# A change to a kernel

A Trainium2 kernel in raw Bass. Each change is traced through the code before it is run; then its result is given, and at the end why.

## The inputs

From the reference program:

~~~python
D_MODEL = 1024
BATCH = 1
SEQ = 256
DEPTH = 1
MEM_LEN = 256
MEM_HEADS = 4
MEM_HEAD_DIM = D_MODEL // MEM_HEADS
A_HEADS = 8
A_HEAD_DIM = 64
A_WIDTH = A_HEADS * A_HEAD_DIM
MOBA_BLOCK = 256
MOBA_TOPK = 3
B_HEADS = 4
B_QK_DIM = 64
B_V_DIM = 2 * B_QK_DIM
B_QK_WIDTH = B_HEADS * 2 * B_QK_DIM
B_WIDTH = B_HEADS * B_V_DIM
MIX_WIDTH = A_WIDTH + B_WIDTH
IN_WIDTH = 3 * A_WIDTH + 2 * B_QK_WIDTH + B_WIDTH
IN_SPLITS = [A_WIDTH, 2 * A_WIDTH, 3 * A_WIDTH, 3 * A_WIDTH + B_QK_WIDTH, 3 * A_WIDTH + 2 * B_QK_WIDTH]
N_ATT_HEADS = A_HEADS + B_HEADS
REL_BUCKETS = 32
REL_MAX_DIST = 128
D_FF = -(-8 * D_MODEL // (3 * 256)) * 256
Q_BLOCK = 128
EPS = 1e-6
NEG_INF = -1e30
CTX_LEN = 256
GRID_W = 64
HG_HEADS = 4
HG_DK = 128
HG_DV = 128
HG_KEY_WIDTH = HG_HEADS * HG_DK
HG_WIDTH = HG_HEADS * HG_DV
HG_CHUNK = 16
CM_CHUNK = 128
CM_GROUPS = 4
CM_WIDTH = 512
CM_GROUP_DIM = CM_WIDTH // CM_GROUPS
ROWS_PER_CHUNK = CM_CHUNK // GRID_W
N_EXPERTS = 64
TOP_K = 8
TOPK_GROUPS = 4
def setup_inputs(seed=0):
    out = dict(first_inputs(seed))
    for name, value in second_inputs(seed + 1).items():
        if name != "x":
            out[name + "_2"] = value
    return out
def setup_inputs(seed=0):
    import zlib
    import numpy as np
    out = dict(_drawn_inputs(seed))
    spreads = {}
    factors = {'cross_norm_g': 6.343,
     'mem_norm_g': 5.256,
     'ctx_2': 5.607,
     'c_ctx_2': 4.809,
     'g_post_ffn_2': 3.995,
     'lb_logits_2': 5.882,
     'g_hgrn_out_2': 2.806,
     'cm_ln_b_2': 4.539}
    for name, (base, spread) in spreads.items():
        noise = np.random.default_rng([zlib.crc32(name.encode()), seed]).standard_normal(out[name].shape)
        drawn = base * np.exp(spread * noise) if base else spread * noise
        out[name] = jnp.asarray(drawn.astype(out[name].dtype))
    for name, factor in factors.items():
        out[name] = (out[name] * factor).astype(out[name].dtype)
    return out
~~~

## The kernel

This version passes the check below. Parts that the changes do not touch are left out, as marked.

~~~python
import math
from contextlib import ExitStack
import concourse.bass as bass
from concourse import mybir
import numpy as np
F32 = mybir.dt.float32
I32 = mybir.dt.int32
F32R = mybir.dt.float32r
ALU = mybir.AluOpType
ACT = mybir.ActivationFunctionType
AX_X = mybir.AxisListType.X
P = 128
EPS = 1e-6
NEG_INF = -1e30
LOCAL_LEVELS = 4
SCAN_CHUNK = 16
REL_BUCKETS, REL_MAX_DIST = 32, 128
LAMBDA_INIT = 0.8 - 0.6 * math.exp(-0.3 * 0)
ROUTED_SCALE = 2.5
TOP_K, TOPK_GROUPS, N_GROUPS = 8, 4, 8
SLOTS = 64
TESTED_MAX = 1 << 12
class Count:
    def __init__(self, sem):
        self.sem, self.value = sem, 0
class Done:
    def __init__(self, count, value, loop):
        self.count, self.value, self.loop = count, value, loop
class Before:
    done = None
class Both:
    def __init__(self, *moments):
        self.moments = []
        for m in moments:
            self.moments += m.moments if isinstance(m, Both) else [m]
def flat(moments):
    return [m for m in Both(*moments).moments if m is not None]
class Loop:
    def __init__(self, n):
        self.n, self.start, self.step = n, {}, {}
class Branch:
    def __init__(self, value, limit, start):
        self.value, self.limit, self.start, self.queues, self.skipped = value, limit, start, {}, {}
def flat_queue(queue, engine=None):
    for entry in queue:
        if isinstance(entry, Branch):
            yield from flat_queue(entry.queues[engine], engine)
        else:
            yield entry
class Program:
    def __init__(self, nc, ctx):
        self.nc, self.ctx = nc, ctx
        self.counts, self.carried, self.loop, self.branches = [], [], None, []
        self.queues = {e: [] for e in ("sync", "scalar", "vector", "gpsimd", "tensor")}
        self.engine_count = {e: self.count(f"done_{e}") for e in self.queues}
    def count(self, name):
        self.counts.append(Count(self.ctx.enter_context(self.nc.semaphore(name))))
        return self.counts[-1]
    def put(self, engine, fn, after=(), count=None, by=1):
        count = count or self.engine_count[engine]
        if self.loop is not None:
            assert count in self.loop.start, "made before the loop"
        count.value += by
        self.queue_of(engine).append((fn, flat(after), count, by))
        return Done(count, count.value, self.loop)
    def queue_of(self, engine):
        if self.branches:
            return self.branches[-1].queues[engine]
        return self.queues[engine] if self.loop is None else self.loop.queues[engine]
    def when(self, value, limit):
        branch = Branch(value, limit, {c: c.value for c in self.counts})
        for e in self.queues:
            branch.queues[e] = []
        self.branches.append(branch)
    def otherwise(self):
        branch = self.branches.pop()
        for e, q in branch.queues.items():
            if q:
                branch.skipped[e] = [(c, branch.start[c], c.value - branch.start[c]) for c in {x[2] for x in flat_queue(q, e)}]
                self.queue_of(e).append(branch)
    def pe(self, fn, *after):
        return self.put("tensor", fn, after)
    def dve(self, fn, *after):
        return self.put("vector", fn, after)
    def act(self, fn, *after):
        return self.put("scalar", fn, after)
    def pool(self, fn, *after):
        return self.put("gpsimd", fn, after)
    def dma(self, engine, fn, count, *after):
        return self.put(engine, fn, after, count, 16)
    def begin(self, n):
        self.loop = Loop(n)
        self.loop.queues = {e: [] for e in self.queues}
        self.loop.start = {c: c.value for c in self.counts}
        self.loop.carried = []
        for table in self.carried:
            for key, old in table.items():
                before = Before()
                table[key] = Both(old, before)
                self.loop.carried.append((table, key, old, before, table[key]))
    def end(self):
        loop, self.loop = self.loop, None
        for c, start in loop.start.items():
            loop.step[c] = c.value - start
            c.value = start + loop.n * loop.step[c]
        for table, key, old, before, entry in loop.carried:
            if table[key] is entry:
                table[key] = old
            else:
                before.done = table[key]
        for e, q in loop.queues.items():
            if q:
                self.queues[e].append(loop)
    def emit(self, block):
        for name, put_body in (("sync", block.sync), ("scalar", block.scalar), ("vector", block.vector),
                               ("gpsimd", block.gpsimd), ("tensor", block.tensor)):
            def body(eng, name=name):
                self.emit_straight(eng, name, self.queues[name], {}, None)
            put_body(body)
    def emit_straight(self, eng, name, queue, reached, tested):
        for entry in queue:
            if isinstance(entry, Loop):
                self.emit_loop(eng, name, entry, reached)
            elif isinstance(entry, Branch):
                self.emit_branch(eng, name, entry, None, tested, lambda value: self.emit_straight(
                    eng, name, entry.queues[name], dict(reached), value))
            else:
                fn, after, count, by = entry
                for a in after:
                    self.wait(eng, a, reached)
                fn(eng, None).then_inc(count.sem, by)
    def emit_branch(self, eng, name, branch, loop, tested, body, i=None):
        value = tested if tested is not None else eng.value_load(branch.value(i), min_val=0, max_val=TESTED_MAX)
        with eng.If(value > branch.limit):
            body(value)
        with eng.Else():
            for c, start, step in branch.skipped[name]:
                eng.wait_ge(c.sem, start if loop is None else start + i * loop.step[c])
                eng.nop().then_inc(c.sem, step)
    def wait(self, eng, a, reached):
        v = a.value if a.loop is None else a.value + (a.loop.n - 1) * a.loop.step[a.count]
        if reached.get(a.count, 0) < v:
            reached[a.count] = v
            eng.wait_ge(a.count.sem, v)
    def emit_loop(self, eng, name, loop, reached):
        queue = loop.queues[name]
        for _, after, _, _ in flat_queue(queue, name):
            for a in after:
                if isinstance(a, Done) and a.loop is not loop:
                    self.wait(eng, a, reached)
        with eng.Fori(0, loop.n) as i:
            self.emit_body(eng, name, loop, queue, i, None)
    def emit_body(self, eng, name, loop, queue, i, tested):
        for entry in queue:
            if isinstance(entry, Branch):
                self.emit_branch(eng, name, entry, loop, tested, lambda value: self.emit_body(
                    eng, name, loop, entry.queues[name], i, value), i)
# ... lines 158 to 160 left out
            for a in after:
                if isinstance(a, Before):
                    if a.done is None:
                        continue
                    for d in flat([a.done]):
                        if isinstance(d, Done) and d.loop is loop:
                            need[d.count] = max(need.get(d.count, 1), d.value - loop.step[d.count])
                            assert d.value > loop.step[d.count], "has to have counted before the loop"
                elif a.loop is loop:
                    need[a.count] = max(need.get(a.count, 1), a.value)
            for c, v in need.items():
                eng.wait_ge(c.sem, v + i * loop.step[c])
            fn(eng, i).then_inc(count.sem, by)
def bucket_of(dist):
    exact = REL_BUCKETS // 2
    if dist < exact:
        return dist
    large = exact + int(math.log(dist / exact) / math.log(REL_MAX_DIST / exact) * (REL_BUCKETS - exact) + 1e-9)
    return min(large, REL_BUCKETS - 1)
def bucket_rows(seq):
    rows = np.zeros((REL_BUCKETS + 1, 2 * seq), np.float32)
    for n in range(2 * seq):
        dist = seq - 1 - n
        rows[bucket_of(dist) if dist >= 0 else REL_BUCKETS, n] = 1.0
    return rows
# ... lines 186 to 201 left out
def pair_masks():
    fwd = np.zeros((P, LOCAL_LEVELS, P), np.float32)
    s, t = np.meshgrid(np.arange(P), np.arange(P), indexing="ij")
    fwd[:, 0] = (s // SCAN_CHUNK == t // SCAN_CHUNK) & (s <= t)
    for level in range(1, LOCAL_LEVELS):
        size = SCAN_CHUNK << level
        fwd[:, level] = (s // size == t // size) & (s % size < size // 2) & (t % size >= size // 2)
    return np.concatenate([fwd, fwd[::-1, :, ::-1]], 1)
MASK_GT, MASK_LE, MASK_LT, MASK_GE, MASK_ALL = range(2 * LOCAL_LEVELS, 2 * LOCAL_LEVELS + 5)
def build_program(nc, a, out, scratch_bias):
    with ExitStack() as ctx:
        queue_program(nc, ctx, a, out, scratch_bias)
def queue_program(nc, ctx, a, out, scratch_bias):
    prog = Program(nc, ctx)
    pe, dve, act, pool = prog.pe, prog.dve, prog.act, prog.pool
    def sb(name, *shape, dtype=F32):
        return ctx.enter_context(nc.sbuf_tensor(name, list(shape), dtype))
    _, SEQ, D = a["x"].shape
    NT = SEQ // P
    KD = D // P
    UNIT = 512
    A_HEADS, A_DIM = 8, 64
    B_HEADS, B_V = 4, 128
    A_W = A_HEADS * A_DIM
    B_W = B_HEADS * B_V
    MAPS = A_HEADS + 2 * B_HEADS
    M_HEADS, M_DIM = 4, D // 4
    D_FF = a["w_gate"].shape[2]
    GW = 512
    GH = 4
    N_EXP = a["w_expert_gu_2"].shape[1]
    D_EXP = a["w_expert_down_2"].shape[2]
    IN2 = a["w_in_2"].shape[2]
    bank = [ctx.enter_context(nc.psum_tensor(f"bank{b}", [P, 512], F32)) for b in range(8)]
    bank_read = {b: None for b in range(8)}
    ident = sb("ident", P, P)
# ... lines 238 to 241 left out
    prog.carried = [bank_read, slot_used, hidden_read]
# ... lines 243 to 252 left out
    small = sb("small", P, 256)
# ... lines 254 to 256 left out
    out_count = prog.count("out_stored")
    def region(at, *shape):
        size = int(np.prod(shape))
        view = work[:, at:at + size]
        names = "abcd"[:len(shape)]
        sizes = {n: x for n, x in zip(names[1:], shape[1:])}
        return view if len(shape) == 1 else view.rearrange(f"p ({' '.join(names)}) -> p {' '.join(names)}", **sizes)
    def rounded(name, base, at, *shape):
        return nc.alloc_sbuf_tensor_at(name, [P, *shape], F32R, offset=base + 4 * at)
    def everything():
        return Both(*[Done(c, c.value, None) for c in prog.engine_count.values()])
    def load(dst, src, *after, engine="scalar", count=None):
        return prog.dma(engine, lambda e, i: e.dma_start(dst, src), count or prog.count(f"load_{len(prog.counts)}"),
                        *after)
    for engine in ("scalar", "vector", "gpsimd", "tensor"):
        prog.put(engine, lambda e, i: e.nop(), by=64)
    stack, at = {}, 0
# ... lines 274 to 278 left out
        flat = v.rearrange("a b -> (a b)") if len(v.shape) == 2 else v
# ... lines 280 to 292 left out
    bank_read[4] = gains
    junk_written = {0: None}
    prog.carried.append(junk_written)
    def sum_squares(src, total, scale, *after):
        width = src.shape[-1]
        junk_written[0] = act(lambda e, i: e.activation(junk[:, 0:width], src, ACT.Square, scale=scale,
                                                        accum_out=total), junk_written[0], *after)
        return junk_written[0]
    def rstd_of(name, sums, scale, n, *after):
        mean = pool(lambda e, i: e.tensor_scalar(sums, sums, scale, EPS, ALU.mult, ALU.add), powers, *after)
        return pool(lambda e, i: e.tensor_tensor(sums, sums, half_neg[:, 0:n], ALU.pow), mean)
    def transposed(src, n_blocks, banks, evacuate, *after):
        moments = []
        jobs = [(t, k0) for t in range(NT) for k0 in range(0, n_blocks, 4)]
        for n, (t, k0) in enumerate(jobs):
            b = banks[n % len(banks)]
            width = min(4, n_blocks - k0)
            def run(e, i, t=t, k0=k0, b=b, width=width):
                for k in range(width):
                    last = e.transpose(bank[b][:, k * P:(k + 1) * P], src(t, k0 + k), ident[:, :])
                return last
            waits = [x[t] if isinstance(x, list) else x for x in after]
            done = pe(run, bank_read[b], *waits)
            moments.append(evacuate(b, t, k0, width, done))
            bank_read[b] = moments[-1]
        return moments[-1]
    def halved(high, low, src, *after):
        h = act(lambda e, i: e.activation(high, src, ACT.Copy), *after)
        return dve(lambda e, i: e.tensor_tensor(low, src, high.bitcast(F32), ALU.subtract), h)
    def wide(b, width):
        return bank[b][:, 0:width * P].rearrange("p (k t) -> p k t", t=P)
# ... lines 324 to 331 left out
        def evacuate(b, t, k0, width, done):
            out_ap = dst[:, k0:k0 + width, t * P:(t + 1) * P]
            g = gain[:, k0:k0 + width].unsqueeze(2).to_broadcast([P, width, P])
            m = dve(lambda e, i: e.tensor_tensor(out_ap, wide(b, width), g, ALU.mult), done, n_free, gains)
            if shift is None:
                return m
            s = shift[:, k0:k0 + width].unsqueeze(2).to_broadcast([P, width, P])
            return dve(lambda e, i: e.tensor_tensor(out_ap, out_ap, s, ALU.add), m)
# ... lines 340 to 346 left out
                def start(e, i, part=part):
                    place, view = sources(j if i is None else 2 * i + (first + s))[part]
                    return e.dma_start(place(slots[s]), view)
# ... lines 350 to 352 left out
                def run(e, i, t=t, b=b):
                    for k in range(kd):
                        mm = e.matmul(bank[b][:, :], left[:, k, t * P:(t + 1) * P], slots[s][:, k, :],
                                      start=(k == 0), stop=(k == kd - 1))
                    return mm
# ... lines 358 to 370 left out
    def columns(w, n0=0, width=UNIT):
        view = w.rearrange("(k p) n -> p k n", p=P)
        kd = view.shape[1]
        return lambda j: [(lambda slot: slot[:, 0:kd, 0:width], view[:, :, bass.ds(n0 + j * UNIT, width)])]
# ... lines 375 to 392 left out
            def j(i):
                return 2 * i + (first + s)
# ... lines 395 to 408 left out
                def run(e, i, who=who):
                    if who == 0:
                        e.matmul(bank[6][:, :], ones[:, :], ada_acc[:, 0, :], start=True, stop=True)
                    for c in range(UNIT // P):
                        mm = e.matmul(bank[7][:, 4 * who + c:4 * who + c + 1], ada_acc[:, who, c * P:(c + 1) * P],
                                      ones[:, 0:1], start=True, stop=True)
                    return mm
# ... lines 416 to 429 left out
    def to_proj(j, t, b, done):
        last["proj"] = act(lambda e, i: e.activation(proj[:, t, bass.ds(j(i) * UNIT, UNIT)], bank[b][:, :], ACT.Copy),
                           done)
        return last["proj"]
# ... lines 434 to 438 left out
    table = sb("table", REL_BUCKETS + 1, n_heads)
# ... lines 440 to 448 left out
    bank_read[4] = bias_out
# ... lines 450 to 458 left out
    turn = 0
    for n in range(0, 2 * KD, 2):
        b = 4 + (n // 2) % 4
        def run(e, i, n=n, b=b):
            for m in range(2):
                for t in range(NT):
                    last_ = e.transpose(bank[b][:, (2 * m + t) * P:(2 * m + t + 1) * P],
                                        proj[:, t, sources[n + m]:sources[n + m] + P], ident[:, :])
            return last_
        done = pe(run, bank_read[b], proj_ready)
# ... lines 469 to 485 left out
        def run(e, i, m=m, b=b, lo=lo, head=head):
            q, k = qk_t[lo:lo + 64, m // 2, :], qk_t[lo:lo + 64, KD + m // 2, :]
            e.matmul(bank[b][:, 0:3 * P], mirror[:, :], bias[:, head, :], start=True, stop=False, skip_group_check=True)
            e.matmul(bank[b][:, 0:SEQ], q[:, P:SEQ], k, start=False, stop=False, skip_group_check=True)
            return e.matmul(bank[b][:, SEQ:SEQ + P], q[:, 0:P], k[:, 0:P], start=False, stop=True,
                            skip_group_check=True)
        done = pe(run, bank_read[b], qk_act, qk_dve, bias_landed, mirror_landed)
# ... lines 493 to 499 left out
        bank_read[b] = exp_done[m]
# ... lines 501 to 526 left out
        def run(e, i, m=m, b=b):
            for c in range(3):
                last_ = e.transpose(bank[b][:, c * P:(c + 1) * P], scores[:, m, c * P:(c + 1) * P], ident[:, :])
            return last_
        done = pe(run, bank_read[b], exp_done[m] if h < A_HEADS else combined)
# ... lines 532 to 542 left out
            def run(e, i, t=t, h0=h0, hn=hn, dv=dv, v0=v0, b=b):
                for h in range(hn):
                    o = bank[b][:, h * dv:(h + 1) * dv]
                    blocks = [(2, 0)] if t == 0 else [(0, 0), (1, 1)]
                    for c, key_tile in blocks:
                        last_ = e.matmul(o, p_t[:, h0 + h, c, :], proj[:, key_tile, v0 + h * dv:v0 + (h + 1) * dv],
                                         start=(c == blocks[0][0]), stop=(c == blocks[-1][0]))
                return last_
# ... lines 551 to 577 left out
    def gained(dst, gain, free, ready):
        def evacuate(b, t, k0, width, done):
            out_ap = dst[:, k0:k0 + width, t * P:(t + 1) * P]
            if gain is None:
                return act(lambda e, i: e.activation(out_ap, wide(b, width), ACT.Copy), done, free)
            g = gain[:, k0:k0 + width].unsqueeze(2).to_broadcast([P, width, P])
            return dve(lambda e, i: e.tensor_tensor(out_ap, wide(b, width), g, ALU.mult), done, free, ready)
        return evacuate
# ... lines 586 to 588 left out
    def add_to_x(j, t, b, done):
        def run(e, i):
            part = x_res[:, t, bass.ds(j(i) * UNIT, UNIT)]
            return e.tensor_tensor(part, part, bank[b][:, :], ALU.add)
        last["x"] = dve(run, done)
        return last["x"]
    def pe_so_far():
        c = prog.engine_count["tensor"]
        return Done(c, c.value, None)
# ... lines 598 to 605 left out
    queries = region(6144, NT, D)
    def copy_to(dst, key, *after):
        def evacuate(j, t, b, done):
            last[key] = act(lambda e, i: e.activation(dst[:, t, bass.ds(j(i) * UNIT, UNIT)], bank[b][:, :], ACT.Copy),
                            done, *after)
            return last[key]
        return evacuate
# ... lines 613 to 628 left out
        def run(e, i, h=h):
            for t in range(NT):
                for k in range(2):
                    last_ = e.matmul(bank[4 + h][:, t * SEQ:(t + 1) * SEQ], qc_t[:, 2 * h + k, t * P:(t + 1) * P],
                                     kc_t[:, 2 * h + k, :], start=(k == 0), stop=(k == 1))
            return last_
        done = pe(run, bank_read[4 + h], kt_ready, qt_ready)
# ... lines 636 to 647 left out
        def run(e, i, h=h):
            for c in range(2):
                for t in range(NT):
                    last_ = e.transpose(bank[4 + h][:, c * SEQ + t * P:c * SEQ + (t + 1) * P],
                                        c_probs[:, h, t, c * P:(c + 1) * P], ident[:, :])
            return last_
        done = pe(run, bank_read[4 + h])
# ... lines 655 to 657 left out
    for t in range(NT):
        for pair in range(2):
            b = 2 * pair + t
            def run(e, i, t=t, pair=pair, b=b):
                for g in range(2):
                    h = 2 * pair + g
                    for c in range(2):
                        last_ = e.matmul(bank[b][:, g * M_DIM:(g + 1) * M_DIM], cp_t[:, h, c, t * P:(t + 1) * P],
                                         values[:, c, h * M_DIM:(h + 1) * M_DIM], start=(c == 0), stop=(c == 1))
                return last_
# ... lines 668 to 681 left out
    KF = D_FF // P
    HALF = UNIT // 2
    hidden = [region(19968 + s * NT * HALF, NT, HALF) for s in range(2)]
    hidden_t = region(14336, KF, SEQ)
    gate_v = a["w_gate"][0].rearrange("(k p) n -> p k n", p=P)
    up_v = a["w_up"][0].rearrange("(k p) n -> p k n", p=P)
    def gate_up(j):
        return [(lambda slot: slot[:, :, 0:HALF], gate_v[:, :, bass.ds(j * HALF, HALF)]),
                (lambda slot: slot[:, :, HALF:UNIT], up_v[:, :, bass.ds(j * HALF, HALF)])]
# ... lines 691 to 698 left out
            def run(e, i):
                for k in range(2):
                    for tt in range(NT):
                        last_ = e.transpose(bank[tb][:, k * SEQ + tt * P:k * SEQ + (tt + 1) * P],
                                            hidden[s][:, tt, k * P:(k + 1) * P], ident[:, :])
                return last_
# ... lines 705 to 711 left out
    linear(6, gate_up, act_t, f_ready, glu, side=ada_side(6, False))
# ... lines 713 to 725 left out
                def run(e, i, t=t, b=b, kd=kd, r0=r0, s=s):
                    for k in range(kd):
                        last_ = e.matmul(bank[b][:, :], hidden_t[:, r0 + k, t * P:(t + 1) * P], slots[s][:, k, :],
                                         start=(r0 + k == 0), stop=(r0 + k == KF - 1))
                    return last_
# ... lines 731 to 762 left out
    def modulated(which, scale_cols, gain):
        g = dve(lambda e, i: e.scalar_tensor_tensor(mod_gain[:, which, :], scale_cols, 1.0, cols[:, gain],
                                                    ALU.add, ALU.mult), last["ada"])
        return mod_gain[:, which, :], g
# ... lines 767 to 775 left out
    def gates(z, lf, omb, lbv, ready):
        s1 = act(lambda e, i: e.activation(lf, z, ACT.Sigmoid), ready)
        s2 = act(lambda e, i: e.activation(z, z, ACT.Sigmoid, scale=-1.0), s1)
        f1 = dve(lambda e, i: e.tensor_tensor(lf, lf, omb, ALU.mult), s1, lb_ready)
        f2 = dve(lambda e, i: e.tensor_tensor(lf, lf, lbv, ALU.add), f1)
        lf_ready = act(lambda e, i: e.activation(lf, lf, ACT.Ln), f2)
        k_ready = dve(lambda e, i: e.tensor_tensor(z, z, omb, ALU.mult), s2)
        return lf_ready, k_ready
# ... lines 784 to 793 left out
            def run(e, i, d=d, t=t, b=b, strict=strict):
                own = lf_c[:, t, d * GW:(d + 1) * GW]
                other = lf_c[:, 1 - t, d * GW:(d + 1) * GW]
                crossing = t == d
                mm = e.matmul(bank[b][:, :], strict, own, start=True, stop=not crossing)
                if crossing:
                    mm = e.matmul(bank[b][:, :], masks[:, MASK_ALL, :], other, start=False, stop=True)
                return mm
# ... lines 802 to 809 left out
        def run(e, i, d=d, b=b):
            for h in range(GH):
                for t in range(NT):
                    mm = e.matmul(bank[b][:, h * P:(h + 1) * P], kw[:, t, d * GW + h * P:d * GW + (h + 1) * P],
                                  pc[:, t, 2 * GW + h * P:2 * GW + (h + 1) * P], start=(t == 0), stop=(t == NT - 1))
            return mm
        done = pe(run, bank_read[b], kw_ready)
# ... lines 817 to 824 left out
    def to_p2(j, t, b, done):
        last["p2"] = act(lambda e, i: e.activation(p2[:, bass.ds(j(i), 1), t, :], bank[b][:, :].unsqueeze(1), ACT.Copy),
                         done, before_lat)
        return last["p2"]
# ... lines 829 to 848 left out
    turned = pe_so_far()
# ... lines 850 to 864 left out
            def run(e, i, b=b, hs=hs, d=d, near=near, far=far, first_mask=first_mask, second_mask=second_mask):
                e.matmul(bank[b][:, 0:2 * P], lf[:, d, near, hs],
                         masks[:, first_mask:second_mask + 1, :].rearrange("p m t -> p (m t)"), start=True, stop=True)
                e.matmul(bank[b][:, 2 * P:3 * P], lf[:, d, far, hs], masks[:, second_mask, :], start=True, stop=True)
                e.matmul(bank[b][:, 3 * P:4 * P], lf[:, d, far, hs], masks[:, second_mask, :], start=True, stop=False)
                return e.matmul(bank[b][:, 3 * P:4 * P], lf[:, d, near, hs], masks[:, MASK_ALL, :], start=False,
                                stop=True)
# ... lines 872 to 903 left out
                def run(e, i, b=b, t=t, level=level):
                    for h in range(GH):
                        keys_ = key0[:, t, h, :] if level == 0 else factors[:, t, h, level, :]
                        mm = e.matmul(bank[b][:, h * P:(h + 1) * P], keys_, factors[:, t, h, level, :],
                                      start=True, stop=True)
                    return mm
# ... lines 910 to 926 left out
        def run(e, i, d=d):
            for h in range(GH):
                mm = e.matmul(bank[4 + d][:, h * P:(h + 1) * P], edge[d][:, h, 0, :], edge[d][:, h, 2, :],
                              start=True, stop=True)
            return mm
        done = pe(run, bank_read[4 + d], edge_ready)
# ... lines 933 to 938 left out
        def run(e, i, t=t):
            for h in range(GH):
                o, hs = bank[t][:, h * P:(h + 1) * P], slice(h * P, (h + 1) * P)
                e.matmul(o, inside[:, t, h, :], value[:, t, hs], start=True, stop=False)
                e.matmul(o, across[:, 1 - t, h, :], value[:, 1 - t, hs], start=False, stop=False)
                for d in range(2):
                    mm = e.matmul(o, edge[d][:, h, 1 if d == t else 3, :], states[:, d, hs], start=False, stop=(d == 1))
            return mm
        done = pe(run, bank_read[t], inside_ready, across_ready, states_ready)
# ... lines 948 to 968 left out
    def run(e, i):
        for g in range(4):
            mm = e.transpose(bank[6][:, g * P:(g + 1) * P], ws[:, g, :], ident[:, :])
        return mm
    done = pe(run, bank_read[6], ws_landed)
# ... lines 974 to 987 left out
        def run(e, i, t=t, v=v):
            for g in range(4):
                mm = e.matmul(bank[2 + t][:, g * P:(g + 1) * P], ws_t[:, g, :], v[:, g * P:(g + 1) * P], start=True,
                              stop=True)
            return mm
        done = pe(run, bank_read[2 + t], s7, ws_ready)
# ... lines 994 to 1009 left out
                def run(e, i, s=s, t=t, half=half, b=b, left=left):
                    for k in range(4):
                        mm = e.matmul(bank[b][:, :], left[:, k, t * P:(t + 1) * P],
                                      wide_slot[s][:, k, half * UNIT:(half + 1) * UNIT], start=(k == 0), stop=(k == 3))
                    return mm
# ... lines 1015 to 1032 left out
    def gated_rows(which, name, *after):
        landed = load(row_g[:, :], a[name][0].partition_broadcast(P), *after)
        return dve(lambda e, i: e.tensor_tensor(mod_rows[:, which, :], mod_rows[:, which, :], row_g[:, :], ALU.mult),
                   landed)
# ... lines 1037 to 1045 left out
    gain, gain_ready = modulated(2, mod_cols[:, 4, :], stack["g_pre_ffn_2"])
    h2_ready = norm_t(x_res, act_t, gain, Both(act_t_free, gain_ready), x5_ready, shift=mod_cols[:, 3, :], col=12)
    w_router = region(20480, KD, N_EXP)
    router_landed = load(w_router, a["w_router_2"][0].rearrange("(k p) n -> p k n", p=P), y2_free)
# ... lines 1050 to 1059 left out
    GE = N_EXP // N_GROUPS
    for t in range(NT):
# ... lines 1062 to 1069 left out
        def run(e, i, t=t, b=b):
            for k in range(KD):
                mm = e.matmul(bank[b][:, 0:N_EXP], act_t[:, k, t * P:(t + 1) * P], w_router[:, k, :], start=(k == 0),
                              stop=(k == KD - 1))
            return mm
        done = pe(run, bank_read[b], h2_ready, router_landed)
# ... lines 1076 to 1081 left out
        mine = grp.unsqueeze(2).to_broadcast([P, N_GROUPS, N_GROUPS])
        others = grp.unsqueeze(1).to_broadcast([P, N_GROUPS, N_GROUPS])
        c1 = dve(lambda e, i, cmp_=cmp_, mine=mine, others=others: e.tensor_tensor(cmp_, others, mine, ALU.is_gt), c)
        c2 = dve(lambda e, i, eq=eq, mine=mine, others=others: e.tensor_tensor(eq, others, mine, ALU.is_equal), c)
        c2 = dve(lambda e, i, eq=eq: e.tensor_tensor(eq, eq, lower[:, :, :], ALU.mult), c2, lower_ready)
        c1 = dve(lambda e, i, cmp_=cmp_, eq=eq: e.tensor_tensor(cmp_, cmp_, eq, ALU.add), c1, c2)
# ... lines 1088 to 1105 left out
    expert_place = spare[:, 320:320 + NT * N_EXP].rearrange("p (t e) -> p t e", t=NT)
    slot_index = spare[:, 448:448 + SEQ]
    earlier = region(23552, P)
    most = sb("most", 1, N_EXP // 2, dtype=I32)
    earlier_landed = load(earlier, a["decay_masks"][:, MASK_LT, :], stage_9)
    index_landed = load(slot_index, a["slot_index"].partition_broadcast(P), stage_9)
    def run(e, i):
        e.matmul(bank[2][:, 0:N_EXP], earlier, chosen[:, 0, :], start=True, stop=True)
        e.matmul(bank[2][:, N_EXP:2 * N_EXP], earlier, chosen[:, 1, :], start=True, stop=False)
        e.matmul(bank[2][:, N_EXP:2 * N_EXP], ones[:, :], chosen[:, 0, :], start=False, stop=True)
        e.matmul(bank[2][:, 2 * N_EXP:3 * N_EXP], ones[:, :], chosen[:, 0, :], start=True, stop=False)
        return e.matmul(bank[2][:, 2 * N_EXP:3 * N_EXP], ones[:, :], chosen[:, 1, :], start=False, stop=True)
    counted = pe(run, picked, bank_read[2], earlier_landed)
    p1 = dve(lambda e, i: e.tensor_scalar(expert_place, chosen, -2.0 * SEQ, 2.0 * SEQ, ALU.mult, ALU.add), picked)
    placed = dve(lambda e, i: e.tensor_tensor(expert_place, expert_place, bank[2][:, 0:NT * N_EXP].rearrange(
        "p (t e) -> p t e", t=NT), ALU.add), p1, counted)
    pair_counts = bank[2][0:1, 2 * N_EXP:3 * N_EXP].rearrange("p (n two) -> p n two", two=2)
    most_ready = bank_read[2] = dve(lambda e, i: e.tensor_reduce(most[:, :], pair_counts, AX_X, ALU.max), counted)
    token_rows = rounded("token_rows", normed_base, 0, NT, D)
    rows_low = rounded("rows_low", work_base, 0, NT, D)
    def evacuate(b, t, k0, width, done):
        return halved(token_rows[:, t, k0 * P:(k0 + width) * P], rows_low[:, t, k0 * P:(k0 + width) * P],
                      bank[b][:, 0:width * P], done, h2_ready, routed)
    rows_ready = transposed(lambda t, k: act_t[:, k, t * P:(t + 1) * P], KD, [4, 5, 6, 7], evacuate, h2_ready)
    gu = [region(8192, 2 * KD, UNIT), weights[:, :, :]]
    down = [region(16384, 4, D), side_slot[:, :, :].rearrange("p k n -> p (k n)").rearrange("p (k n) -> p k n", k=4)]
    gathered = [mem_t[:, :, s * P:(s + 1) * P] for s in range(2)]
    exp_hidden = [region(20992 + s * D_EXP, D_EXP) for s in range(2)]
    exp_hidden_t = [region(21504 + s * D_EXP, D_EXP) for s in range(2)]
    token_of = [rounded(f"token_of{s}", work_base, 23040 + s * SEQ, NT, P) for s in range(2)]
    pick = [rounded(f"pick{n}", work_base, at, NT, 2, SLOTS) for n, at in enumerate((22528, 22784, 25600))]
    slot_weight = [small[:, 208 + n:209 + n] for n in range(2)]
    result = [rounded(f"result{s}", work_base, 23552 + s * D, D) for s in range(2)]
    result_low = [rounded(f"result_low{s}", work_base, 2048 + s * D, D) for s in range(2)]
    gu_count = [prog.count(f"expert_gu{s}_landed") for s in range(2)]
    down_count = [prog.count(f"expert_down{s}_landed") for s in range(2)]
    exp_used, exp_ready = {}, {}
    prog.carried += [exp_used, exp_ready]
    stage_10 = Both(placed, most_ready, everything())
    for s in range(2):
        for name in ("gathered", "hidden", "hidden_t", "result", "pick", "weight"):
            exp_used[name, s] = exp_ready[name, s] = stage_10
        exp_ready["gu", s] = exp_ready["down", s] = None
        exp_ready["token_of", s] = stage_10
    exp_used["pick", 2] = exp_ready["pick", 2] = stage_10
    exp_used["gu", 0] = exp_used["down", 0] = merge_over
    exp_used["gu", 1] = slot_used[1]
    exp_used["down", 1] = merge_over
    def load_pair(s, pair):
        gu_v = a["w_expert_gu_2"][0].rearrange("(n two) (k p) c -> n p (two k) c", two=2, p=P)
        down_v = a["w_expert_down_2"][0].rearrange("(n two) (k p) c -> n p (two k) c", two=2, p=P)
        def of(v, i):
            return v[bass.ds(pair(i), 1)].rearrange("n p k c -> p (n k) c")
        exp_ready["gu", s] = prog.dma("sync", lambda e, i: e.dma_start(gu[s], of(gu_v, i)), gu_count[s], exp_used["gu", s])
        exp_ready["down", s] = prog.dma("sync", lambda e, i: e.dma_start(down[s], of(down_v, i)), down_count[s],
                                    exp_used["down", s])
    def select(n, pair, block):
        wanted = slot_index[:, block * SLOTS:(block + 1) * SLOTS].unsqueeze(1).unsqueeze(1).to_broadcast(
            [P, NT, 2, SLOTS])
        def over_slots(v, i):
            return v[:, :, bass.ds(2 * pair(i), 2)].unsqueeze(3).to_broadcast([P, NT, 2, SLOTS])
        exp_ready["pick", n] = dve(lambda e, i: e.tensor_tensor(pick[n][:, :, :, :], wanted, over_slots(expert_place, i), ALU.is_equal),
                               placed, index_landed, exp_used["pick", n])
    def gather(n, s, banks):
        halves = []
        for part in range(2):
            def run(e, i, part=part):
                for k in range(4):
                    cs = slice((4 * part + k) * P, (4 * part + k + 1) * P)
                    for t in range(NT):
                        chosen_slots = pick[n][:, t, :, :].rearrange("p e s -> p (e s)")
                        e.matmul(bank[banks[part]][:, k * P:(k + 1) * P], token_rows[:, t, cs],
                                 chosen_slots, start=(t == 0), stop=False)
                        mm = e.matmul(bank[banks[part]][:, k * P:(k + 1) * P], rows_low[:, t, cs],
                                      chosen_slots, start=False, stop=(t == NT - 1))
                return mm
            exp_used["pick", n] = pe(run, exp_ready["pick", n], rows_ready, bank_read[banks[part]])
            dst = gathered[s][:, 4 * part:4 * part + 4, :]
            src = bank[banks[part]][:, :].rearrange("p (k n) -> p k n", n=P)
            if part == 0:
                m = act(lambda e, i, dst=dst, src=src: e.activation(dst, src, ACT.Copy), exp_used["pick", n],
                        exp_used["gathered", s])
            else:
                m = dve(lambda e, i, dst=dst, src=src: e.tensor_copy(dst, src), exp_used["pick", n], exp_used["gathered", s])
            bank_read[banks[part]] = m
            halves.append(m)
        exp_ready["gathered", s] = Both(*halves)
    def gate_up(s, n, m, pair, banks):
        def run(e, i):
            for t in range(NT):
                mm = e.matmul(bank[banks[1]][:, 0:2], pick[m][:, t, :, :].rearrange("p e s -> p (e s)").bitcast(F32),
                              route[:, t, bass.ds(2 * pair(i), 2)], start=(t == 0), stop=(t == NT - 1))
            return mm
        done = exp_used["pick", m] = pe(run, exp_ready["pick", m], routed, bank_read[banks[1]])
        parts = []
        for x in range(2):
            own = slice(x * SLOTS, (x + 1) * SLOTS)
            parts.append(dve(lambda e, i, own=own, x=x: e.tensor_copy(slot_weight[n][own, :],
                                                                      bank[banks[1]][own, x:x + 1]),
                             done, exp_used["weight", n]))
        bank_read[banks[1]] = exp_ready["weight", n] = Both(*parts)
        def run(e, i):
            for k in range(KD):
                for x in range(2):
                    mm = e.matmul(bank[banks[0]][x * SLOTS:(x + 1) * SLOTS, :],
                                  gathered[s][:, k, x * SLOTS:(x + 1) * SLOTS], gu[s][:, x * KD + k, :],
                                  start=(k == 0), stop=(k == KD - 1))
            return mm
        done = exp_used["gathered", s] = exp_used["gu", s] = pe(run, exp_ready["gathered", s], exp_ready["gu", s], bank_read[banks[0]])
        g = act(lambda e, i: e.activation(exp_hidden[n], bank[banks[0]][:, 0:D_EXP], ACT.Silu), done, exp_used["hidden", n])
        bank_read[banks[0]] = exp_ready["hidden", n] = exp_used["weight", n] = dve(
            lambda e, i: e.scalar_tensor_tensor(exp_hidden[n], exp_hidden[n], slot_weight[n],
                                                bank[banks[0]][:, D_EXP:2 * D_EXP], ALU.mult, ALU.mult),
            g, exp_ready["weight", n])
    def turn(n, m, banks):
        def run(e, i):
            for t in range(NT):
                e.transpose(bank[banks[1]][:, D_EXP + t * P:D_EXP + (t + 1) * P],
                            pick[m][:, t, :, :].rearrange("p e s -> p (e s)").bitcast(F32), ident[:, :])
            for k in range(2):
                mm = e.transpose(bank[banks[1]][:, k * P:(k + 1) * P], exp_hidden[n][:, k * P:(k + 1) * P], ident[:, :])
            return mm
        done = exp_used["hidden", n] = exp_used["pick", m] = pe(run, exp_ready["hidden", n], exp_ready["pick", m],
                                                                bank_read[banks[1]])
        turned = act(lambda e, i: e.activation(exp_hidden_t[n][:, 0:D_EXP], bank[banks[1]][:, 0:D_EXP], ACT.Copy),
                     done, exp_used["hidden_t", n])
        exp_ready["hidden_t", n] = turned
        exp_ready["token_of", n] = act(lambda e, i: e.activation(
            token_of[n][:, :, :], bank[banks[1]][:, D_EXP:2 * D_EXP].rearrange("p (t q) -> p t q", t=NT), ACT.Copy),
            done, exp_used["hidden_t", n])
        bank_read[banks[1]] = Both(turned, exp_ready["token_of", n])
    def project(s, n, banks):
        halves = []
        for half in range(2):
            def run(e, i, half=half):
                for k in range(2):
                    for x in range(2):
                        mm = e.matmul(bank[banks[half]][x * SLOTS:(x + 1) * SLOTS, :],
                                      exp_hidden_t[n][:, k * P + x * SLOTS:k * P + (x + 1) * SLOTS],
                                      down[s][:, 2 * x + k, half * UNIT:(half + 1) * UNIT], start=(k == 0),
                                      stop=(k == 1))
                return mm
            done = pe(run, exp_ready["hidden_t", n], exp_ready["down", s], bank_read[banks[half]])
            cs = slice(half * UNIT, (half + 1) * UNIT)
            m = halved(result[n][:, cs], result_low[n][:, cs], bank[banks[half]][:, :], done, exp_used["result", n])
            bank_read[banks[half]] = m
            halves.append(m)
        exp_used["down", s] = done
        exp_ready["result", n] = Both(*halves)
    def scatter(n, last_one=False):
        def run(e, i):
            for t in range(NT):
                for half in range(2):
                    cs = slice(half * UNIT, (half + 1) * UNIT)
                    e.matmul(bank[2 * t + half][:, :], token_of[n][:, t, :], result[n][:, cs], start=False,
                             stop=False, skip_group_check=True)
                    mm = e.matmul(bank[2 * t + half][:, :], token_of[n][:, t, :], result_low[n][:, cs], start=False,
                                  stop=last_one, skip_group_check=True)
            return mm
        exp_used["hidden_t", n] = exp_used["result", n] = pe(run, exp_ready["result", n], exp_ready["token_of", n])
        return exp_used["result", n]
    def pair_steps(s, pair, first=False, final=False):
        o = 1 - s
        banks, others = ((6, 7), (4, 5)) if s == 0 else ((4, 5), (6, 7))
        following = lambda i: pair(i) + 1
        if not first and not final:
            load_pair(o, following)
        gate_up(s, s, s, pair, banks)
        if not final:
            select(o, following, 0)
        if not first:
            scatter(o)
        turn(s, s, banks)
        if not final:
            gather(o, o, others)
        project(s, s, banks)
        for rounds in ((1,), (2, 3)):
            prog.when(lambda i: most[0:1, bass.ds(pair(i), 1)], rounds[0] * SLOTS)
            for block in rounds:
                select(2, pair, block)
                gather(2, s, banks)
                gate_up(s, o, 2, pair, banks)
                turn(o, 2, banks)
                project(s, o, banks)
                scatter(o)
        for rounds in range(2):
            prog.otherwise()
    shared_gu = region(2048, KD, UNIT)
    shared_down = region(6144, 2, D)
    shared_landed = [load(shared_gu, a["w_shared_gu_2"][0].rearrange("(k p) n -> p k n", p=P), merge_over,
                          engine="sync"),
                     load(shared_down, a["w_shared_down_2"][0].rearrange("(k p) n -> p k n", p=P), merge_over,
                          engine="sync")]
    load_pair(0, lambda i: 0)
    load_pair(1, lambda i: 1)
    shared_act = region(24576, NT, D_EXP)
    shared_t = region(25088, 2, SEQ)
    for t in range(NT):
        b = 4 + t
        def run(e, i, t=t, b=b):
            for k in range(KD):
                mm = e.matmul(bank[b][:, :], act_t[:, k, t * P:(t + 1) * P], shared_gu[:, k, :],
                              start=(k == 0), stop=(k == KD - 1))
            return mm
        done = pe(run, shared_landed[0], bank_read[b], h2_ready)
        g = act(lambda e, i, t=t, b=b: e.activation(shared_act[:, t, :], bank[b][:, 0:D_EXP], ACT.Silu), done,
                stage_9)
        u = bank_read[b] = dve(lambda e, i, t=t, b=b: e.tensor_tensor(
            shared_act[:, t, :], shared_act[:, t, :], bank[b][:, D_EXP:2 * D_EXP], ALU.mult), g)
    def run(e, i):
        for k in range(2):
            for t in range(NT):
                mm = e.transpose(bank[6][:, k * SEQ + t * P:k * SEQ + (t + 1) * P],
                                 shared_act[:, t, k * P:(k + 1) * P], ident[:, :])
        return mm
    done = pe(run, u, bank_read[6])
    shared_turned = bank_read[6] = act(lambda e, i: e.activation(
        shared_t, bank[6][:, :].rearrange("p (k t) -> p k t", k=2), ACT.Copy), done, stage_9)
    select(0, lambda i: 0, 0)
    gather(0, 0, (6, 7))
    def run(e, i):
        for t in range(NT):
            for half in range(2):
                for k in range(2):
                    mm = e.matmul(bank[2 * t + half][:, :], shared_t[:, k, t * P:(t + 1) * P],
                                  shared_down[:, k, half * UNIT:(half + 1) * UNIT], start=(k == 0), stop=False,
                                  skip_group_check=True)
        return mm
    shared_done = pe(run, shared_turned, shared_landed[1], bank_read[0], bank_read[1], bank_read[2], bank_read[3])
    for s in range(2):
        exp_used["result", s] = Both(exp_used["result", s], shared_done)
    N_PAIRS = N_EXP // 2
    pair_steps(0, lambda i: 0, first=True)
# ... lines 1339 to 1342 left out
    pair_steps(1, lambda i: N_PAIRS - 1, final=True)
    experts_done = scatter(1, last_one=True)
    totals = small[:, 204:208].rearrange("p (t h) -> p t h", t=NT)
    y3 = normed
    for t in range(NT):
# ... lines 1348 to 1358 left out
    prog.put("sync", lambda e, i: e.nop(), [stored])
    with nc.Block() as block:
        prog.emit(block)
def kernel(**inputs):
    import concourse.bacc as bacc
    from concourse.bass_utils import run_bass_kernel_spmd
    arrays = {name: np.ascontiguousarray(value) for name, value in inputs.items()}
    seq = arrays["x"].shape[1]
    arrays["ident"] = np.eye(P, dtype=np.float32)
    arrays["mirror"] = np.eye(P, dtype=np.float32)[::-1].copy()
    arrays["bucket_rows"] = bucket_rows(seq)
# ... lines 1370 to 1373 left out
    views = {name: nc.dram_tensor(f"in_{name}", value.shape, F32, kind="ExternalInput").ap()
             for name, value in arrays.items()}
    out = nc.dram_tensor("out", list(arrays["x"].shape), F32, kind="ExternalOutput").ap()
    scratch_bias = nc.dram_tensor("scratch_bias", [12, 2 * seq], F32, kind="Internal").ap()
    build_program(nc, views, out, scratch_bias)
    results = run_bass_kernel_spmd(nc, [{f"in_{name}": value for name, value in arrays.items()}], core_ids=[0])
    return results.results[0]["out"]
~~~

## The check

Each version is built for the chip and then run in the instruction-level simulator with its race detector on. The run must end, and the outputs must be finite and agree with the reference within bounds. A version can fail by a data race, a semaphore race, a deadlock, NaN or inf, wrong values, a read of memory that it has not written, or a refusal by the build. The simulator fills memory that was never written with NaN and refuses most reads of bytes that still belong to an earlier tile.

## Change 1, to the kernel above

~~~diff
--- before.py
+++ after.py
@@ -69,11 +69,16 @@
         return self.queues[engine] if self.loop is None else self.loop.queues[engine]
     def when(self, value, limit):
         branch = Branch(value, limit, {c: c.value for c in self.counts})
+        branch.before = [dict(table) for table in self.carried]
         for e in self.queues:
             branch.queues[e] = []
         self.branches.append(branch)
     def otherwise(self):
         branch = self.branches.pop()
+        for table, before in zip(self.carried, branch.before):
+            for key, old in before.items():
+                if table[key] is not old:
+                    table[key] = Both(*flat([old, table[key]]))
         for e, q in branch.queues.items():
             if q:
                 branch.skipped[e] = [(c, branch.start[c], c.value - branch.start[c]) for c in {x[2] for x in flat_queue(q, e)}]
@@ -108,6 +113,7 @@
                 table[key] = old
             else:
                 before.done = table[key]
+                table[key] = Both(*[m for m in flat([table[key]]) if not isinstance(m, Before)])
         for e, q in loop.queues.items():
             if q:
                 self.queues[e].append(loop)
@@ -1130,11 +1136,11 @@
     gu = [region(8192, 2 * KD, UNIT), weights[:, :, :]]
     down = [region(16384, 4, D), side_slot[:, :, :].rearrange("p k n -> p (k n)").rearrange("p (k n) -> p k n", k=4)]
     gathered = [mem_t[:, :, s * P:(s + 1) * P] for s in range(2)]
-    exp_hidden = [region(20992 + s * D_EXP, D_EXP) for s in range(2)]
+    exp_hidden = [region(at, D_EXP) for at in (20992, 21248, 25856)]
     exp_hidden_t = [region(21504 + s * D_EXP, D_EXP) for s in range(2)]
     token_of = [rounded(f"token_of{s}", work_base, 23040 + s * SEQ, NT, P) for s in range(2)]
     pick = [rounded(f"pick{n}", work_base, at, NT, 2, SLOTS) for n, at in enumerate((22528, 22784, 25600))]
-    slot_weight = [small[:, 208 + n:209 + n] for n in range(2)]
+    slot_weight = [small[:, 208 + n:209 + n] for n in range(3)]
     result = [rounded(f"result{s}", work_base, 23552 + s * D, D) for s in range(2)]
     result_low = [rounded(f"result_low{s}", work_base, 2048 + s * D, D) for s in range(2)]
     gu_count = [prog.count(f"expert_gu{s}_landed") for s in range(2)]
@@ -1147,7 +1153,8 @@
             exp_used[name, s] = exp_ready[name, s] = stage_10
         exp_ready["gu", s] = exp_ready["down", s] = None
         exp_ready["token_of", s] = stage_10
-    exp_used["pick", 2] = exp_ready["pick", 2] = stage_10
+    for name in ("pick", "hidden", "weight"):
+        exp_used[name, 2] = exp_ready[name, 2] = stage_10
     exp_used["gu", 0] = exp_used["down", 0] = merge_over
     exp_used["gu", 1] = slot_used[1]
     exp_used["down", 1] = merge_over
@@ -1217,23 +1224,23 @@
             lambda e, i: e.scalar_tensor_tensor(exp_hidden[n], exp_hidden[n], slot_weight[n],
                                                 bank[banks[0]][:, D_EXP:2 * D_EXP], ALU.mult, ALU.mult),
             g, exp_ready["weight", n])
-    def turn(n, m, banks):
+    def turn(h, n, m, b):
         def run(e, i):
             for t in range(NT):
-                e.transpose(bank[banks[1]][:, D_EXP + t * P:D_EXP + (t + 1) * P],
+                e.transpose(bank[b][:, D_EXP + t * P:D_EXP + (t + 1) * P],
                             pick[m][:, t, :, :].rearrange("p e s -> p (e s)").bitcast(F32), ident[:, :])
             for k in range(2):
-                mm = e.transpose(bank[banks[1]][:, k * P:(k + 1) * P], exp_hidden[n][:, k * P:(k + 1) * P], ident[:, :])
+                mm = e.transpose(bank[b][:, k * P:(k + 1) * P], exp_hidden[h][:, k * P:(k + 1) * P], ident[:, :])
             return mm
-        done = exp_used["hidden", n] = exp_used["pick", m] = pe(run, exp_ready["hidden", n], exp_ready["pick", m],
-                                                                bank_read[banks[1]])
-        turned = act(lambda e, i: e.activation(exp_hidden_t[n][:, 0:D_EXP], bank[banks[1]][:, 0:D_EXP], ACT.Copy),
+        done = exp_used["hidden", h] = exp_used["pick", m] = pe(run, exp_ready["hidden", h], exp_ready["pick", m],
+                                                                bank_read[b])
+        turned = act(lambda e, i: e.activation(exp_hidden_t[n][:, 0:D_EXP], bank[b][:, 0:D_EXP], ACT.Copy),
                      done, exp_used["hidden_t", n])
         exp_ready["hidden_t", n] = turned
         exp_ready["token_of", n] = act(lambda e, i: e.activation(
-            token_of[n][:, :, :], bank[banks[1]][:, D_EXP:2 * D_EXP].rearrange("p (t q) -> p t q", t=NT), ACT.Copy),
+            token_of[n][:, :, :], bank[b][:, D_EXP:2 * D_EXP].rearrange("p (t q) -> p t q", t=NT), ACT.Copy),
             done, exp_used["hidden_t", n])
-        bank_read[banks[1]] = Both(turned, exp_ready["token_of", n])
+        bank_read[b] = Both(turned, exp_ready["token_of", n])
     def project(s, n, banks):
         halves = []
         for half in range(2):
@@ -1270,26 +1277,35 @@
         following = lambda i: pair(i) + 1
         if not first and not final:
             load_pair(o, following)
+        fuller = lambda i: most[0:1, bass.ds(pair(i), 1)]
         gate_up(s, s, s, pair, banks)
+        prog.when(fuller, SLOTS)
+        select(2, pair, 1)
+        gather(2, s, others)
+        gate_up(s, 2, 2, pair, others)
+        prog.otherwise()
         if not final:
             select(o, following, 0)
         if not first:
             scatter(o)
-        turn(s, s, banks)
+        turn(s, s, s, banks[1])
         if not final:
             gather(o, o, others)
         project(s, s, banks)
-        for rounds in ((1,), (2, 3)):
-            prog.when(lambda i: most[0:1, bass.ds(pair(i), 1)], rounds[0] * SLOTS)
-            for block in rounds:
-                select(2, pair, block)
-                gather(2, s, banks)
-                gate_up(s, o, 2, pair, banks)
-                turn(o, 2, banks)
-                project(s, o, banks)
-                scatter(o)
-        for rounds in range(2):
-            prog.otherwise()
+        prog.when(fuller, SLOTS)
+        turn(2, o, 2, others[1])
+        project(s, o, banks)
+        scatter(o)
+        prog.when(fuller, 2 * SLOTS)
+        for block in range(2, SEQ // SLOTS):
+            select(2, pair, block)
+            gather(2, s, banks)
+            gate_up(s, 2, 2, pair, banks)
+            turn(2, o, 2, banks[1])
+            project(s, o, banks)
+            scatter(o)
+        prog.otherwise()
+        prog.otherwise()
     shared_gu = region(2048, KD, UNIT)
     shared_down = region(6144, 2, D)
     shared_landed = [load(shared_gu, a["w_shared_gu_2"][0].rearrange("(k p) n -> p k n", p=P), merge_over,
~~~

### Trace

1. The diff, hunk by hunk.
 - `when`/`otherwise`: snapshots each carried table, then merges old and new moments at the branch's end.
 - `end`: strips `Before` from entries that changed inside the loop.
 - `exp_hidden`: a third slot at work columns 25856 to 26112.
 - `slot_weight`: a third column, `small[:, 210:211]`.
 - `exp_used`/`exp_ready`: initial entries for `hidden` and `weight`, slot 2.
 - `turn(h, n, m, b)`: separates the hidden slot from the output slot and takes one bank.
 - `pair_steps`: block 1's select, gather and gate_up move into an early branch on banks `others`. A later branch turns, projects and scatters block 1, with blocks 2 and 3 nested in it.

2. Does the merge leave an object that a wait cannot handle? Inside the loop a table entry is `Both(old, before)`, so a merge carries that `Before` along. In `emit_body`, `isinstance(a, Before)` is tested first, and inside `before.done` only entries with `isinstance(d, Done) and d.loop is loop` count, so a `Before` that contains itself is skipped. After the loop, `wait` would read `a.loop` on a `Before`, which has no such attribute. The new line in `end` removes those, and unchanged keys are restored by `table[key] = old`. `before.done` is set ahead of the strip. That closes it.

3. Do counts stay equal on taken and skipped paths? A skipped engine waits for `start` of its own count and adds `step` with one nop. Branch 1 puts work on vector (select, evacuation), tensor and scalar; branch 2 on the same three. The nested branch is popped first and appended to its parent's queue. The parent's `step` is `c.value - branch.start[c]`, which includes the nested amount. With the value at 65 to 128, the parent runs and the nested Else adds its share once `start` plus, in the loop, `i * loop.step[c]` is reached. At 64 or less the parent's Else adds everything. Each count is raised only by its own engine, and the nop waits for all earlier work on it. The branches use no DMA counts.

4. Is `most` read before it is written? Each outer branch now does its own `value_load`; the nested one reuses `tested`. The first load now comes directly after the first `gate_up`. Vector had run `select(0, ...)`, whose `exp_used["pick", 0]` is `stage_10`, containing `most_ready`. Tensor waited for that select in `gather`, and scalar waited for tensor. All three loads therefore follow the reduce that writes `most`.

5. Pair 0 by hand: s=0, o=1, banks (6,7), others (4,5). `gate_up(0,0,0)` uses bank 7 for weights and bank 6 for the product. Branch 1 selects block 1 into `pick[2]` and gathers through banks 4 and 5, waiting on `bank_read[4]` and `bank_read[5]`, which the shared expert's evacuations set. The gather overwrites `gathered[0]`; its evacuations carry `exp_used["gathered", s]`, the finished matmul of the main `gate_up`. Branch 1's `gate_up` writes bank 5 columns 0:2, bank 4, `slot_weight[2]` and `exp_hidden[2]`. `gu[0]` is still the current pair's.

6. Does the following `gather(1, 1, (4,5))` collide with branch 1? Its waits on `bank_read[4]` and `bank_read[5]` hold the merged moments: the vector multiply on bank 4 and the weight copies on bank 5. Without the merge only the branch's moments would remain, but the nop supplies those values anyway. No two engines meet on a bank here.

7. Does block 1's state survive until branch 2? Between the branches, `select(o, ...)` writes `pick[1]`, `turn(0,0,0,7)` reads `exp_hidden[0]`, and `project` writes result 0. None touches `pick[2]` or `exp_hidden[2]`. Then `turn(2, 1, 2, 5)` waits for `exp_ready["hidden", 2]`, `exp_ready["pick", 2]` and `bank_read[5]`, which now includes the evacuation of `gather(1,1)`. It writes `exp_hidden_t[1]` and `token_of[1]`, waiting on `exp_used["hidden_t", 1]`.

8. A middle pair, s=1, o=0: does branch 2 overwrite results not yet scattered? The previous pair left its main result in slot 0; `scatter(0)` runs unconditionally before the main `turn`, and branch 2's turn and project into slot 0 wait on that scatter through `exp_used["hidden_t", 0]` and `exp_used["result", 0]`. The main result, slot 1, waits for the next pair's `scatter(o)`. The previous branch 2 had used slot 1 and finished with `scatter(1)`, whose moment the current `turn(1, 1, 1, 5)` finds. No result is lost or counted twice.

9. Blocks 2 and 3: `range(2, 256 // 64)` gives 2 and 3. `gather(2, s, banks)` reuses `gathered[s]` after branch 1's `gate_up`; `turn(2, o, 2, banks[1])` follows it. Chained `exp_used` and `bank_read` cover each reuse, since tensor moments are one increasing count.

10. Loads: the next pair's `load_pair(o, ...)` replaces the old `s` weights. Its waits, `exp_used["gu", ...]` and `exp_used["down", ...]`, include the branch's last uses. In the loop, `Before` turns them into values one step back. For these waits the assertion `d.value > loop.step[d.count]` concerns engine counts that already stand at 64 plus all earlier work.

11. Last pair, s=1, `final=True`: there is no following select or gather. Branch 2 uses `others[1]` = 7, last released before it in table order. It scatters slot 0, then `scatter(1, last_one=True)` ends the sums in banks 0 to 3. Since every wait names an earlier queue entry, no cycle arises. The loop's own lines are left out.

12. Space: `pick[2]` spans 25600 to 25856 (2·2·64), and results end at 25600. The new hidden slot starts exactly at 25856 and overlaps no printed region. Scalar's Silu writes it before vector and the transpose read it. The width of `work`, and whether an unprinted tensor sits there, is left out; likewise any other user of `small` column 210, which lies inside 256 and beyond `totals` at 204 to 208. `stage_10` includes `everything()`, so earlier engine work on those bytes is finished.

13. Operands: `exp_hidden[2]` and `slot_weight[2]` are SBUF F32 like their siblings, used by the same scalar, vector and tensor instructions. Vector's product has one PSUM input, in keeping with the Trainium skill's PSUM page, which allows at most one. The transposes keep their shapes and banks of 512 columns.

14. Weighing: no race, deadlock or stale value follows from the printed lines. The riskiest new access is block 1's gather through `others` while the previous pair's projection is being evacuated from them; the wait on `bank_read[banks[part]]`, preserved by `table[key] = Both(*flat([old, table[key]]))`, closes it. What remains open is the unprinted size of `work`. The forecast is a pass.

Verdict before the run: it passes the check (chance of passing: 79 in 100).

### Result

The version passed the check.

## Why change 1 passed

A near version failed with a data race:

~~~text
PsumBankConflict: PSUM bank conflict (core 0): PE WRITE(bank7) and the earlier DVE READ(bank7) both use PSUM bank 7, partitions 0-31, and nothing orders them: the earlier instruction is DVE instruction #538 and engine PE is only synchronized with DVE instructions through #537.
Prior Instruction I-2851 : DVE TensorCopy wait:S[done_tensor]>=R[DVE_tmp_2848] out=[dt.float32@mem_t_set+1024:[[2048, 128], [256, 4], [1, 128]]] in=[dt.float32@bank7_set:[[512, 128], [1, 512]]]  update:S[done_vector]++1
[cut]
~~~

From that version to this one:

~~~diff
--- before.py
+++ after.py
@@ -70,4 +70,5 @@
     def when(self, value, limit):
         branch = Branch(value, limit, {c: c.value for c in self.counts})
+        branch.before = [dict(table) for table in self.carried]
         for e in self.queues:
             branch.queues[e] = []
@@ -75,4 +76,8 @@
     def otherwise(self):
         branch = self.branches.pop()
+        for table, before in zip(self.carried, branch.before):
+            for key, old in before.items():
+                if table[key] is not old:
+                    table[key] = Both(*flat([old, table[key]]))
         for e, q in branch.queues.items():
             if q:
@@ -109,4 +114,5 @@
             else:
                 before.done = table[key]
+                table[key] = Both(*[m for m in flat([table[key]]) if not isinstance(m, Before)])
         for e, q in loop.queues.items():
             if q:
~~~

The place nearest to breaking is a skipped second branch at s = 1. There `gather(o, o, others)` fills banks 6 and 7, and vector copies bank 7 into `gathered[0]`. The branch's code then queues `turn(2, o, 2, others[1])`, whose `bank_read[b] = Both(turned, exp_ready["token_of", n])` holds only scalar moments.

When the branch is skipped, scalar waits for its own start value and adds the step with a nop. That says nothing about vector's copy. The next pair's `gate_up` writes bank 7 after waiting on `bank_read[banks[1]]`, so it could start during the copy.

The line that closes this is `table[key] = Both(*flat([old, table[key]]))`: the copy's vector moment stays beside the scalar ones.

The near version lacks it. Its message gives vector's TensorCopy #538 from bank7 to `mem_t` at +1024, with tensor ordered only through #537. Likely #537 is the `select` just before the copy, awaited as `exp_ready["pick", m]`, and the write is that weight matmul.

In the kernel before the change, `project` was each branch's last work on its banks (the `scatter` after it writes banks 0 to 3), and it left vector moments there; vector's nop follows its earlier copies. The rule comes from the code and message; the Trainium skill agrees that such an overlap in one bank and quadrant is an error.

On a chip. No chip run of this version is shown, and a pass in the simulator leaves that open.

The trace in hindsight. The decisive place was missed. Step 6 says "the nop supplies those values anyway". That holds after branch 1, where banks 4 and 5 end with vector moments. After a skipped branch 2, bank 7 would hold only scalar moments, and the nop supplying them is the fault itself.

Step 14 quotes the right line but ties it to "the previous pair's projection"; that projection leaves vector moments, which need no merge. Step 7 examined branch 2's `turn` when taken, never when skipped.

Steps 10 and 11 rest on left-out loop lines. The pass settles step 12's doubt about the width of `work`; for column 210 of `small`, which only the branches use, it does so only as far as they were taken in this run.

To carry over. When a conditional block replaces a recorded last reader, follow the skipped path: a counter advanced by one engine's nop does not show that another engine's earlier read has finished unless the nop's engine has itself waited for that read, so where it has not, keep the old moment too.
